# Two-layer trunk with windowed attention, recurrences, cross-attention and feed-forward blocks

A Trainium2 kernel in Tile, and a series of changes to it. Each change is traced through the code, then its result is given.

Activations stay in SBUF as `X`, with features on partitions and 288 tokens (256 prompt, 32 sample) along the free dimension. Each block starts with `norm_prep`, which splits the gained input into `xh` and `xl` and returns the inverse RMS as `rbc`; projections run as three TensorE matmuls on high and low parts in `mm3`. Attention and recurrence chains are Python generators that `tick` advances during projections, after every fourth `k`, so that their ScalarE, VectorE and GpSimd work is traced among the matmuls. Tiles come from tagged pools with a fixed number of slots (`s5` 15, `g` 8, `m1` 8, `sm` 4 PSUM banks). Dependency tracking supplies every semaphore, and a slot returns to its tag once all accessors of its tile are done.

## The inputs

The reference program's inputs, by name, type and shape:

~~~text
x_prompt: float32 [1, 256, 1024]
x_sample: float32 [8, 4, 1024]
cache_swa_k: float32 [2, 8, 128, 2, 64]
cache_swa_v: float32 [2, 8, 128, 2, 64]
state_lru_h: float32 [2, 8, 512]
state_lru_conv: float32 [2, 8, 3, 512]
state_gla_s: float32 [2, 8, 4, 64, 128]
cache_mem_k: float32 [2, 8, 256, 4, 128]
cache_mem_v: float32 [2, 8, 256, 4, 128]
state_ffn_conv: float32 [2, 8, 2, 5632]
mem_prompt: float32 [1, 256, 1024]
norm_mix_g: float32 [2, 1024]
w_in: float32 [2, 1024, 6416]
swa_qn_g: float32 [2, 64]
swa_kn_g: float32 [2, 64]
swa_sink: float32 [2, 8]
lru_conv_w: float32 [2, 4, 512]
lru_conv_b: float32 [2, 512]
lru_wa: float32 [2, 8, 64, 64]
lru_ba: float32 [2, 512]
lru_wx: float32 [2, 8, 64, 64]
lru_bx: float32 [2, 512]
lru_lambda: float32 [2, 512]
gla_wa2: float32 [2, 16, 256]
gla_ba: float32 [2, 256]
gla_on_g: float32 [2, 128]
w_branch_a: float32 [2, 512, 1024]
w_branch_b: float32 [2, 512, 1024]
w_branch_c: float32 [2, 512, 1024]
w_out: float32 [2, 1024, 1024]
norm_x_g: float32 [2, 1024]
norm_mem_g: float32 [2, 1024]
x_wq: float32 [2, 1024, 512]
x_wk: float32 [2, 1024, 512]
x_wv: float32 [2, 1024, 512]
x_qn_g: float32 [2, 128]
x_kn_g: float32 [2, 128]
x_wo: float32 [2, 512, 1024]
norm_ffn_g: float32 [2, 1024]
ffn_w_up: float32 [2, 1024, 5632]
ffn_conv_w: float32 [2, 3, 5632]
ffn_conv_b: float32 [2, 5632]
ffn_w_down: float32 [2, 2816, 1024]
~~~

## The kernel

This version passes the check below. Parts that the changes do not touch are left out, as marked.

~~~python
from contextlib import ExitStack
import numpy as np
import concourse.bass as bass
import concourse.tile as tile
from concourse import mybir
from concourse._compat import with_exitstack
F32 = mybir.dt.float32
F32R = mybir.dt.float32r
I32 = mybir.dt.int32
AF = mybir.ActivationFunctionType
ALU = mybir.AluOpType
AX = mybir.AxisListType
P = 128
L = 2
D = 1024
KD = D // P
NP_ = 256
NB = 8
NS = 4
T = NP_ + NB * NS
TB = 96
EPS = 1e-6
NEG = -1e30
I_Q, I_K, I_V, I_XB, I_YB, I_QC, I_KC, I_VC, I_RC, I_G = 0, 4, 5, 6, 10, 14, 16, 18, 22, 26
N_IN = I_G + 24
FT = 22
C_GM, C_GX, C_GF, C_GMEM = 0, 8, 16, 24
C_QN, C_KN, C_SKP, C_SKS = 32, 33, 34, 42
C_LCW, C_LCB, C_LBA, C_LBX, C_LAM = 43, 59, 63, 67, 71
C_GBA, C_GON, C_XQN, C_XKN = 75, 77, 78, 79
C_FCW, C_FCB = 80, 212
C_QNP = 256
N_PRM = 257
FIRST = 5000
AHEAD = 600
RATE = [
    dict(swa=2, gla=2), dict(swa=4, gla=2), dict(swa=4, gla=2), dict(swa=4, gla=2), dict(swa=4, gla=2.5),
    dict(swa=4, gla=3, lru=3), dict(swa=4, gla=3, lru=3), dict(swa=4, gla=3, lru=3),
    dict(gla=3, lru=3), dict(gla=3, lru=4), dict(gla=4), dict(gla=4),
]
_CONST = dict(ident=P, one32=32, two32=32, ones=1, perm=P, sel=4 * P, rc=T, rs=T, m0=P, m1=2 * P, ms=132, mb=2 * NB, gm=P,
              gs=32, rst=T, kb=NB)
N_URGENT = P + 65
_OFF = {}
N_CONST = 0
for _k, _n in _CONST.items():
    _OFF[_k] = N_CONST
    N_CONST += _n
WL = 3 + NP_ + NB * 7
WO = WL - 3
WF = 2 + NP_ + NB * 6
WFO = WF - 2
@with_exitstack
def trunk(ctx: ExitStack, tc: tile.TileContext, a: dict):
    nc = tc.nc
    V, A, PE, G = nc.vector, nc.scalar, nc.tensor, nc.gpsimd
    cp = ctx.enter_context(tc.tile_pool(name="cp", bufs=1))
    wp = ctx.enter_context(tc.tile_pool(name="wp", bufs=4))
    sp = ctx.enter_context(tc.tile_pool(name="sp", bufs=15))
    kp = ctx.enter_context(tc.tile_pool(name="kp", bufs=5))
    gp = ctx.enter_context(tc.tile_pool(name="gp", bufs=8))
    tp = ctx.enter_context(tc.tile_pool(name="tp", bufs=3))
    mp = ctx.enter_context(tc.tile_pool(name="mp", bufs=2, space=bass.MemoryType.PSUM))
    ps_ = ctx.enter_context(tc.tile_pool(name="ps", bufs=4, space=bass.MemoryType.PSUM))
    uid, loads = [0], [0]
    def nm(s):
        uid[0] += 1
        return f"{s}{uid[0]}"
    def s5(dt=F32):
        return sp.tile([P, 4 * WL], dt, tag="s5", name=nm("s5"))
    def s5t(dt=F32):
        return s5(dt)[:, : 4 * T].rearrange("p (k t) -> p k t", t=T)
    def s5v(n, w, dt=F32):
        return s5(dt)[:, : n * w].rearrange("p (k t) -> p k t", t=w)
    def s4(n, w):
        return kp.tile([P, 1024], F32, tag="s4", name=nm("s4"))[:, : n * w].rearrange("p (k t) -> p k t", t=w)
    def sm(shape, tag, bufs=3, dt=F32):
        return tp.tile(shape, dt, tag=tag, bufs=bufs, name=nm(tag))
    def m1(n=T, dt=F32):
        return tp.tile([P, T], dt, tag="m1", bufs=8, name=nm("m1"))[:, :n]
    def g2(w):
        return gp.tile([P, 2, WF], F32, tag="g", name=nm("g")).rearrange("p k t -> p (k t)")[:, :w]
    def psm():
        return ps_.tile([P, 512], F32, tag="sm", name=nm("sm"))
    def pmm():
        return mp.tile([P, 2, 512], F32, tag="mm", name=nm("mm"))
    X = cp.tile([P, KD, T], F32, name="X")
    prm = cp.tile([P, L, N_PRM], F32, name="prm")
    cst = cp.tile([P, N_CONST], F32, name="cst")
    with tc.high_priority(FIRST):
        warm = cp.tile([P, 2], F32, name="warm")
        V.memset(warm, 0.0)
        A.activation(warm[:, 1:2], warm[:, 0:1], AF.Exp)
        nc.sync.dma_start(prm[:, 0, :KD], a["prm"][:, 0, :KD])
        nc.sync.dma_start(X[:, 0:2, :], a["x"][:, 0:2, :])
# ... lines 96 to 101 left out
    nc.sync.dma_start(prm[:, 1], a["prm"][:, 1])
    def cc(k, rows=P):
        return cst[0:rows, _OFF[k] : _OFF[k] + _CONST[k]]
    ident = cc("ident")
    ones = cc("ones")
    xh = cp.tile([P, KD, T], F32R, name="xh")
    xl = cp.tile([P, KD, T], F32R, name="xl")
    sp8 = cp.tile([P, L, 4], F32, name="sp8")
    rm = cp.tile([P, 2], F32, name="rm")
    rmb = cp.tile([P, NP_], F32, name="rmb")
    def weights(src, ahead=AHEAD):
        n = src.shape[1]
        loads[0] += 1
        with tc.high_priority(FIRST * 3 // 4 if loads[0] == 1 else ahead):
            st = wp.tile([P, 1024], F32, tag="wst", bufs=4, name=nm("wst"))
            hi = wp.tile([P, 1024], F32R, tag="whi", bufs=3, name=nm("whi"))
            lo = wp.tile([P, 1024], F32R, tag="wlo", bufs=3, name=nm("wlo"))
            nc.sync.dma_start(st[:, :n], src)
            A.copy(hi[:, :n], st[:, :n])
            V.tensor_sub(lo[:, :n], st[:, :n], hi[:, :n].bitcast(F32))
        return hi, lo
    pace = dict(rates={}, chains={}, credit={})
    def tick():
        for c, n in pace["rates"].items():
            if c in pace["chains"]:
                pace["credit"][c] = pace["credit"].get(c, 0.0) + n / 4
                while pace["credit"][c] >= 1:
                    pace["credit"][c] -= 1
                    pace["chains"][c].step(1)
    def mm3(out, wh, wl, bh, bl, first, last):
        PE.matmul(out, wh, bh, start=first, stop=False)
        PE.matmul(out, wh, bl, start=False, stop=False)
        PE.matmul(out, wl, bh, start=False, stop=last)
    def proj(out, src, nk, bh, bl):
        hi, lo = weights(src)
        for k in range(nk):
            w = slice(k * P, (k + 1) * P)
            mm3(out, hi[:, w], lo[:, w], bh(k), bl(k), k == 0, k == nk - 1)
            if k % 4 == 3:
                tick()
    def split(hi, lo, src):
        A.copy(hi, src)
        V.tensor_sub(lo, src, hi.bitcast(F32))
    def rsqrt(ss, shape, scale):
        n = int(np.prod(shape[1:]))
        def t_(tag):
            t = sm([P, 32], tag)[: shape[0], :n]
            return t if len(shape) == 2 else t.rearrange("p (a b) -> p a b", a=shape[1])
        v, y, t = t_("rv"), t_("ry"), t_("rt")
        V.tensor_scalar(v, ss, scale, EPS, ALU.mult, ALU.add)
        V.tensor_scalar(y.bitcast(I32), v.bitcast(I32), -0.5, 1597463007.0, ALU.mult, ALU.add)
        for _ in range(3):
            V.tensor_mul(t, y, y)
            V.scalar_tensor_tensor(t, t, -0.5, v, ALU.mult, ALU.mult)
            V.scalar_tensor_tensor(y, t, 1.5, y, ALU.add, ALU.mult)
        return y
    def flip(src, n, bw):
        pt = psm()
        for b in range(n):
            PE.transpose(pt[:bw, b * P : (b + 1) * P], src[:, b * bw : (b + 1) * bw], ident)
        return pt[:bw, : n * P].rearrange("p (b j g) -> p b j g", j=4, g=32)
    def norm_prep(l, col):
        pss = psm()
        for k in range(KD):
            g = prm[:, l, col + k : col + k + 1]
            A.activation(xh[:, k, :], X[:, k, :], AF.Copy, scale=g)
            V.scalar_tensor_tensor(xl[:, k, :], X[:, k, :], g, xh[:, k, :].bitcast(F32), ALU.mult, ALU.subtract)
        for k in range(KD):
            sq = m1()
            if loads[0]:
                A.activation(sq, X[:, k, :], AF.Square)
            else:
                G.tensor_mul(sq, X[:, k, :], X[:, k, :])
            q = 32 * (k % 4)
            PE.matmul(pss[q : q + 32, :T], cc("one32"), sq, start=(k < 4), stop=(k >= 4), skip_group_check=True)
        ss = m1()
        A.copy(ss, pss[:, :T])
        pt = flip(ss, 3, TB)
        sr = sm([P, 3], "sr")[:TB]
        V.tensor_reduce(sr, pt[:, :, :, 0], AX.X, ALU.add)
        r = rsqrt(sr, [TB, 3], 1.0 / D)
        pb = psm()
        for b in range(3):
            PE.transpose(pb[:, b * TB : (b + 1) * TB], r[:, b : b + 1].to_broadcast([TB, P]), ident[:TB, :TB])
        rbc = sm([P, T], "rbc", 2)
        A.copy(rbc, pb[:, :T])
        return rbc
    def bc(ap, n):
        return ap.unsqueeze(1).to_broadcast([ap.shape[0], n, ap.shape[1]])
    def head_norm(src, n, ng, scale, nt=T, bw=TB):
        sq = s5()[:, : n * nt].rearrange("p (j t) -> p j t", t=nt)
        A.activation(sq, src, AF.Square)
        pss = psm()
        for j in range(n):
            PE.matmul(pss[32 * j : 32 * j + 32, :nt], cc("one32") if ng == 1 else cc("two32"), sq[:, j], start=True,
                      stop=True, skip_group_check=True)
        yield
        ss = m1(nt)
        A.copy(ss[: 32 * n], pss[: 32 * n, :nt])
        nb = nt // bw
        pt = psm()
        for b in range(nb):
            PE.transpose(pt[:bw, b * P : b * P + 32 * n], ss[: 32 * n, b * bw : (b + 1) * bw], ident[: 32 * n, : 32 * n])
        yield
        cols = pt[:bw, : nb * P].rearrange("p (b j g) -> p b j g", j=4, g=32)[:, :, :n, :ng]
        v = sm([P, 32], "rc")[:bw, : nb * n * ng]
        V.tensor_copy(v.rearrange("p (b j g) -> p b j g", j=n, g=ng), cols)
        r = rsqrt(v, [bw, nb * n * ng], scale)
        yield
        return r
    def spread(r, n, j):
        pb = psm()
        for b in range(3):
            o = b * n + j
            PE.transpose(pb[:, b * TB : (b + 1) * TB], r[:, o : o + 1].to_broadcast([TB, P]), ident[:TB, :TB])
        return pb[:, :T]
    def spread2(r, n):
        pr = psm()
        for b in range(3):
            PE.transpose(pr[: 2 * n, b * TB : (b + 1) * TB], r[:, b * 2 * n : (b + 1) * 2 * n], ident[:TB, :TB])
        rows = m1()[: 2 * n]
        A.copy(rows, pr[: 2 * n, :T])
        def on_rows(j):
            pb = psm()
            PE.matmul(pb[:, :T], cc("sel", 2 * n)[:, j * P : (j + 1) * P], rows, start=True, stop=True)
            return pb[:, :T]
        return on_rows
    def sample(ap):
        return ap.rearrange("p (b s) -> p b s", s=NS)
    def diag(ap):
        return ap.rearrange("p h (b x) -> p h b x", x=36)[:, :, :, :NS]
    def derived():
        lam = prm[:, :, C_LAM : C_LAM + 4]
        e_ = sm([P, L, 4], "sl0", 1)
        d_ = sm([P, L, 4], "sl1", 1)
        q_ = sm([P, L, 4], "sl2", 1)
        A.activation(e_, lam, AF.Abs)
        A.activation(e_, e_, AF.Exp, scale=-1.0)
        V.tensor_scalar(d_, e_, 2.0, None, ALU.add)
        V.reciprocal(d_, d_)
        V.tensor_mul(d_, e_, d_)
        V.tensor_mul(q_, d_, d_)
        V.tensor_scalar(e_, q_, 1.0 / 17.0, None, ALU.mult)
        for n in (15, 13, 11, 9, 7, 5, 3):
            V.scalar_tensor_tensor(e_, e_, 1.0 / n, q_, ALU.add, ALU.mult)
        V.scalar_tensor_tensor(e_, e_, 1.0, d_, ALU.add, ALU.mult)
        V.tensor_scalar(d_, lam, -1.0, 0.0, ALU.mult, ALU.max)
        V.tensor_scalar(e_, e_, -16.0, None, ALU.mult)
        V.scalar_tensor_tensor(sp8, d_, -8.0, e_, ALU.mult, ALU.add)
    def swa(l, Q, KV):
        kf, vf = KV[:, 0, :], KV[:, 1, :]
        pv = psm()
        for b in range(2):
            PE.transpose(pv[:, b * P : (b + 1) * P], vf[:, b * P : (b + 1) * P], ident)
        PE.transpose(pv[:32, 2 * P : 3 * P], vf[:, NP_:T], ident)
        vt = m1(2 * P).rearrange("p (b d) -> p b d", d=P)
        vs = m1(P)[:32]
        A.copy(vt, pv[:, : 2 * P].rearrange("p (b d) -> p b d", d=P))
        A.copy(vs, pv[:32, 2 * P : 3 * P])
        sq = s5t()
        A.activation(sq, Q, AF.Square)
        pq = psm()
        for b in range(2):
            for j in range(4):
                o = b * 8 + j * 2
                PE.matmul(pq[:, o : o + 2], sq[:, j, b * P : (b + 1) * P], cc("two32")[:, :2], start=True, stop=True)
        sblk = m1(2 * P)
        G.memset(sblk, 0.0)
        sb5 = sblk.rearrange("p (b v j s) -> p b v j s", b=NB, v=2, j=4)
        for kv in range(2):
            rows = slice(kv * 64, kv * 64 + 64)
            G.tensor_copy(sb5[rows, :, kv, :, :], sq[rows, :, NP_:T].rearrange("p j (b s) -> p b j s", s=NS))
        for g in range(2):
            PE.matmul(pq[:, 16 + g : 17 + g], sblk[:, g * P : (g + 1) * P], ones, start=True, stop=True)
        rk = yield from head_norm(KV[:, 0:1, :], 1, 2, 1.0 / 64)
        k_rows = spread2(rk, 1)
        rq = rsqrt(pq[:, :18], [P, 18], 1.0 / 64)
        rqs = sm([P, 2], "rqs", 1)
        rqh = sm([P, 2, 2, 4], "rqh", 1)
        V.tensor_scalar(rqh, rq[:, :16].rearrange("p (b j v) -> p b v j", b=2, v=2), 0.125, None, ALU.mult)
        V.tensor_scalar(rqs, rq[:, 16:18], 0.125, None, ALU.mult)
        yield
        qc, qs_ = m1(), m1()
        V.tensor_scalar(qc, cc("rc"), prm[:, l, C_QN : C_QN + 1], None, ALU.mult)
        V.tensor_scalar(qs_, cc("rs"), prm[:, l, C_QNP : C_QNP + 1], None, ALU.mult)
        def rope(x, c, s):
            pr = psm()
            PE.matmul(pr[:, :T], cc("perm"), x, start=True, stop=True)
            t = m1()
            V.tensor_mul(t, pr[:, :T], s)
            V.tensor_mul(x, x, c)
            V.tensor_add(x, x, t)
        V.scalar_tensor_tensor(kf, kf, prm[:, l, C_KN : C_KN + 1], k_rows(0), ALU.mult, ALU.mult)
        rope(kf, cc("rc"), cc("rs"))
        yield
        for j in range(4):
            rope(Q[:, j, :], qc, qs_)
            yield
        oh, ol = s5t(F32R), s5t(F32R)
        for blk in range(2):
            nk = P * (blk + 1)
            qs = slice(blk * P, (blk + 1) * P)
            sink = prm[:, l, C_SKP : C_SKP + 8]
            mask = cc("m1") if blk else cc("m0")
            mx = sm([P, 8], "mx")
            den = sm([P, 8], "den")
            es = sm([P, 8], "es")
            pp = []
            for kv in range(2):
                rows = slice(kv * 64, kv * 64 + 64)
                pt = s5v(4, 2 * P)
                pp.append(pt)
                hb = 2 if blk else 4
                for j0 in range(0, 4, hb):
                    pscore = psm()
# ... lines 317 to 319 left out
                    for j in range(j0, j0 + hb):
                        sc = pscore[:, (j - j0) * nk : (j - j0 + 1) * nk]
                        V.tensor_tensor_reduce(out=pt[:, j, :nk], in0=sc, in1=mask,
                                               scale=rqh[:, blk, kv, j : j + 1], scalar=-3e38, op0=ALU.add,
                                               op1=ALU.max, accum_out=mx[:, kv * 4 + j : kv * 4 + j + 1])
                    yield
            V.tensor_tensor(mx, mx, sink, ALU.max)
            V.tensor_sub(es, sink, mx)
            V.tensor_scalar(mx, mx, -1.0, None, ALU.mult)
            A.activation(es, es, AF.Exp)
            for kv in range(2):
                for j in range(4):
                    h = kv * 4 + j
                    A.activation(pp[kv][:, j, :nk], pp[kv][:, j, :nk], AF.Exp, bias=mx[:, h : h + 1],
                                 accum_out=den[:, h : h + 1])
                yield
            V.tensor_add(den, den, es)
            V.reciprocal(den, den)
            po = psm()
            for kv in range(2):
# ... lines 340 to 343 left out
                ptt = s5v(2, 4 * P)
                for kb in range(blk + 1):
                    ptr = psm()
                    for j in range(4):
                        PE.transpose(ptr[:, j * P : (j + 1) * P], pp[kv][:, j, kb * P : (kb + 1) * P], ident)
                    if kb == 0:
                        A.copy(ptt[:, kb, :], ptr)
                    else:
                        V.tensor_copy(ptt[:, kb, :], ptr)
                    yield
                for kb in range(blk + 1):
                    PE.matmul(po[rows, :], vt[:, kb, rows], ptt[:, kb, :], start=(kb == 0), stop=(kb == blk))
                yield
            pov = po.rearrange("p (j t) -> p j t", t=P)
            A.copy(oh[:, :, qs], pov)
            V.tensor_sub(ol[:, :, qs], pov, oh[:, :, qs].bitcast(F32))
            yield
# ... lines 361 to 363 left out
        nc.sync.dma_start(vc, a["swav"][l])
        qblk = m1(2 * P)
        G.memset(qblk, 0.0)
        qblk = qblk.rearrange("p (b v j s) -> p b v j s", b=NB, v=2, j=4)
# ... lines 368 to 373 left out
        for b in range(NB):
            r = 32 * (b % 4)
            o = 132 * (b // 4)
            PE.matmul(pscore[r : r + 32, o : o + 132], qblk[:, b].rearrange("p v j s -> p (v j s)"), ks[:, b, :],
                      start=True, stop=True)
        pt = m1(264).rearrange("p (g k) -> p g k", k=132)
        mx = sm([P, 8], "mx")[:, :2]
        den = sm([P, 8], "den")[:, :2]
        es = sm([P, 8], "es")[:, :2]
        for g in range(2):
            V.tensor_tensor_reduce(out=pt[:, g, :], in0=pscore[:, g * 132 : g * 132 + 132], in1=cc("ms"),
                                   scale=rqs[:, g : g + 1], scalar=-3e38, op0=ALU.add, op1=ALU.max, accum_out=mx[:, g : g + 1])
        yield
# ... lines 387 to 438 left out
        def s5w():
            return s5v(4, WL)[:, :, :WO]
# ... lines 441 to 670 left out
    def mem_load(l):
        mh = [s5v(4, NP_, F32R), s5v(4, NP_, F32R)]
        ml = [s5v(4, NP_, F32R), s5v(4, NP_, F32R)]
        pss = psm() if l == 0 else None
        for b in range(2):
            with tc.high_priority(AHEAD):
                raw = wp.tile([P, KD, P], F32, tag="wst", bufs=4, name=nm("raw"))
                nc.sync.dma_start(raw, a["mem"][b])
            bs = slice(b * P, (b + 1) * P)
            for k in range(KD):
                g = prm[:, l, C_GMEM + k : C_GMEM + k + 1]
                hi = mh[k // 4][:, k % 4, bs]
                A.activation(hi, raw[:, k], AF.Copy, scale=g)
                V.scalar_tensor_tensor(ml[k // 4][:, k % 4, bs], raw[:, k], g, hi.bitcast(F32), ALU.mult, ALU.subtract)
            if l == 0:
                sq = s5v(KD, P)
                A.activation(sq, raw, AF.Square)
                for k in range(KD):
                    q = 32 * (k % 4)
                    PE.matmul(pss[q : q + 32, bs], cc("one32"), sq[:, k], start=(k < 4 and b == 0), stop=(k >= 4),
                              skip_group_check=True)
        if l == 0:
            ss = m1(NP_)
            A.copy(ss, pss[:, :NP_])
            pt = flip(ss, 2, P)
            sr = sm([P, 3], "sr")[:, :2]
            V.tensor_reduce(sr, pt[:, :, :, 0], AX.X, ALU.add)
            V.tensor_copy(rm, rsqrt(sr, [P, 2], 1.0 / D))
            pb = psm()
            for b in range(2):
                PE.transpose(pb[:, b * P : (b + 1) * P], rm[:, b : b + 1].to_broadcast([P, P]), ident)
            A.copy(rmb, pb[:, :NP_])
        return mh, ml
    def mem_k(l, mh, ml):
        km = s5v(4, NP_)
        for h in (0, 2):
            pm = pmm()
            for i in range(2):
                proj(pm[:, i, :NP_], a["wk"][l, h + i], KD, lambda k: mh[k // 4][:, k % 4], lambda k: ml[k // 4][:, k % 4])
            with tc.high_priority(AHEAD):
                V.tensor_mul(km[:, h : h + 2], pm[:, :, :NP_], bc(rmb, 2))
        return km
    def mem_k_norm(l, km):
        r = run(head_norm(km, 4, 1, 1.0 / P, NP_, P))
        for h in (0, 2):
            pb = psm()
            for i in range(2):
                for b in range(2):
                    PE.transpose(pb[:, i * NP_ + b * P : i * NP_ + b * P + P],
                                 r[:, b * 4 + h + i : b * 4 + h + i + 1].to_broadcast([P, P]), ident)
            V.scalar_tensor_tensor(km[:, h : h + 2], km[:, h : h + 2], prm[:, l, C_XKN : C_XKN + 1],
                                   pb.rearrange("p (h t) -> p h t", t=NP_), ALU.mult, ALU.mult)
        G.dma_start(a["o_mk"][l], km)
# ... lines 724 to 751 left out
                mm3(pm[:, i, :T], hi, lo, bh(k), bl(k), k == 0, k == nk_all - 1)
            with tc.high_priority(AHEAD):
                V.tensor_add(X[:, m : m + 2], X[:, m : m + 2], pm[:, :, :T])
            if out is not None:
                nc.sync.dma_start(out[:, m : m + 2], X[:, m : m + 2])
    def load_kc(l, b):
        kc = s4(4, NP_) if b < 5 else s5v(4, NP_)
        nc.sync.dma_start(kc, a["mk"][l, b])
        return kc
    def load_vc(l, b, new):
        if new is g2:
            vc = [g2(512), g2(512)]
        else:
            t = s4(2, 512)
            vc = [t[:, 0], t[:, 1]]
        for m in range(2):
            nc.sync.dma_start(vc[m], a["mv"][l, b, :, m])
        return vc
    def cross(l, mh, ml, kcs, vcs):
        rbc = norm_prep(l, C_GX)
        km = mem_k(l, mh, ml)
        mem_k_norm(l, km)
        Q, sq, qp = s5t(), s5t(), s5t()
        G.memset(qp, 0.0)
        sqs = m1(P)
        for h in (0, 2):
            pm = pmm()
            for i in range(2):
                proj(pm[:, i, :T], a["wq"][l, h + i], KD, lambda k: xh[:, k, :], lambda k: xl[:, k, :])
            hs = slice(h, h + 2)
            with tc.high_priority(AHEAD):
                V.tensor_mul(Q[:, hs], pm[:, :, :T], bc(rbc, 2))
            A.activation(sq[:, hs], Q[:, hs], AF.Square)
            A.activation(Q[:, hs], Q[:, hs], AF.Copy, scale=prm[:, l, C_XQN : C_XQN + 1])
            G.tensor_copy(sqs.rearrange("p (h t) -> p h t", h=4)[:, hs], sq[:, hs, NP_:T])
            G.tensor_copy(diag(qp)[:, hs], Q[:, hs, NP_:T].rearrange("p h (b s) -> p h b s", s=NS))
        pq = psm()
        for b in range(2):
            for h in range(4):
                PE.matmul(pq[:, b * 4 + h : b * 4 + h + 1], sq[:, h, b * P : (b + 1) * P], ones, start=True, stop=True)
        PE.matmul(pq[:, 8:9], sqs, ones, start=True, stop=True)
        A.activation(warm[:, 1:2], sq[:, 3, :1], AF.Exp, scale=0.0)
        r = rsqrt(pq[:, :9], [P, 9], 1.0 / P)
        rq = sm([P, 9], "rq9", 1)
        V.tensor_scalar(rq, r, P ** -0.5, None, ALU.mult)
        vm = s5v(2, 512)
        mem_v(l, 0, vm, psm(), mh, ml)
        pst, pmv = psm(), psm()
        for b in range(NB):
            for h in range(4):
                PE.matmul(pst[32 * h : 32 * h + 32, :NP_], qp[:, h, 32 * b : 32 * b + 32], kcs[b][:, h], start=(b == 0),
                          stop=(b == NB - 1), skip_group_check=True)
        vcs = vcs + [load_vc(l, b, s4) for b in range(4, NB)]
        ptt = [s5v(4, NP_), s5v(4, NP_)]
        pts, nmx, den = [], [], []
        def scores(b):
            ts = slice(b * P, (b + 1) * P)
            pt = s5v(4, NP_)
            mx = sm([P, 8], "mx")[:, :4]
            dn = sm([P, 8], "den")[:, :4]
            pts.append(pt)
            den.append(dn)
            pm = pmm()
            for h in range(4):
                PE.matmul(pm[:, h // 2, (h % 2) * NP_ : (h % 2 + 1) * NP_], Q[:, h, ts], km[:, h], start=True, stop=True)
            ps3 = pm.rearrange("p i (h t) -> p (i h) t", t=NP_)
            f = rq[:, 4 * b : 4 * b + 4]
            for h in (0, 2):
                V.tensor_reduce(mx[:, h : h + 2], ps3[:, h : h + 2], AX.X, ALU.max, negate=True)
            V.tensor_mul(mx, mx, f)
            for h in range(4):
                A.activation(pt[:, h], ps3[:, h], AF.Exp, bias=mx[:, h : h + 1], scale=f[:, h : h + 1],
                             accum_out=dn[:, h : h + 1])
        def flips(b):
            ts = slice(b * P, (b + 1) * P)
            pt, dn = pts[b], den[b]
            V.reciprocal(dn, dn)
            for h in range(4):
                V.tensor_scalar(pt[:, h], pt[:, h], dn[:, h : h + 1], None, ALU.mult)
            for m in range(2):
                ptr = psm()
                for h in range(4):
                    PE.transpose(ptr[:, h * P : (h + 1) * P], pt[:, h, m * P : (m + 1) * P], ident)
                dst = ptt[m][:, :, ts]
                src = ptr.rearrange("p (h t) -> p h t", t=P)
                if m:
                    V.tensor_copy(dst, src)
                else:
                    A.copy(dst, src)
        pss = m1(2 * P)
        mx1 = sm([P, 8], "mx")[:, :1]
        dn1 = sm([P, 8], "den")[:, :1]
        V.tensor_reduce(mx1, pst[:, :NP_], AX.X, ALU.max, negate=True)
        V.tensor_mul(mx1, mx1, rq[:, 8:9])
        A.activation(pss, pst[:, :NP_], AF.Exp, bias=mx1, scale=rq[:, 8:9], accum_out=dn1)
        scores(0)
        V.reciprocal(dn1, dn1)
        V.tensor_scalar(pss, pss, dn1, None, ALU.mult)
        scores(1)
        ptr = psm()
        pp = [s5t(), s5t()]
        for m in range(2):
            G.memset(pp[m], 0.0)
            PE.transpose(ptr[:, m * P : (m + 1) * P], pss[:, m * P : (m + 1) * P], ident)
        for m in range(2):
            V.tensor_copy(diag(pp[m]), ptr[:, m * P : (m + 1) * P].rearrange("p (h b s) -> p h b s", b=NB, s=NS))
# ... lines 858 to 863 left out
        for b in range(NB):
            vcb = vcs[b]
            for m in range(2):
                for h in range(4):
                    PE.matmul(po[32 * h : 32 * h + 32, :P], pp[m][:, h, 32 * b : 32 * b + 32],
                              vcb[m][:, h * P : (h + 1) * P], start=(b == 0 and m == 0), stop=(b == NB - 1 and m == 1),
                              skip_group_check=True)
        os = m1(P)
        A.copy(os, po[:, :P])
        ptr = psm()
        PE.transpose(ptr[:, :P], os, ident)
# ... lines 875 to 883 left out
        for m in range(0, KD, 2):
            hi, lo = weights(a["wo"][l, m // 2], 0 if m == 2 else AHEAD)
            pm = pmm()
            for i in range(2):
# ... lines 888 to 892 left out
    def ffn(l):
        rbc = norm_prep(l, C_GF)
        fhist = s5()[:, : 4 * FT * NB].rearrange("p (f b s) -> p f b s", b=NB, s=2)
        fout = s5()[:, : 2 * FT * (2 + 2 * NB)].rearrange("p (f b) -> p f b", b=2 + 2 * NB)
        nc.sync.dma_start(fhist, a["fconv"][l])
        hh = [s5t(F32R) for _ in range(6)]
        hl = [s5t(F32R) for _ in range(6)]
        for c in range(FT):
# ... lines 901 to 903 left out
            u = gp.tile([P, 2, WF], F32, tag="g", name=nm("u"))
# ... lines 905 to 913 left out
            y = gp.tile([P, 2, WF], F32, tag="g", name=nm("y"))
# ... lines 915 to 930 left out
    def run(gen):
        while True:
            try:
                next(gen)
            except StopIteration as e:
                return e.value
    class Chain:
        def __init__(self, gen):
            self.gen, self.out, self.done = gen, None, False
        def step(self, n):
            for _ in range(n):
                if self.done:
                    return
                try:
                    next(self.gen)
                except StopIteration as e:
                    self.out, self.done = e.value, True
        def finish(self):
            while not self.done:
                self.step(1)
            return self.out
    def mixers(l):
        rbc = norm_prep(l, C_GM)
        chains, got = {}, {}
        def win(i, n):
            pm = pmm()
            for j in range(n):
                proj(pm[:, j, :T], a["win"][l, i + j], KD, lambda k: xh[:, k, :], lambda k: xl[:, k, :])
            return pm
        def plain(i, n, dst):
            pm = win(i, n)
            with tc.high_priority(AHEAD):
                V.tensor_mul(dst, pm[:, :n, :T], bc(rbc, n))
        pace["chains"] = chains
        pace["credit"] = {}
        def rate(i):
            pace["rates"] = RATE[i]
        Q, KV = s5t(), s5t()
# ... lines 969 to 1024 left out
        def gate(x, r):
            rate(r)
            for m in range(0, KD, 2):
                pm = win(I_G + (m // 2) * 6 + x * 2, 2)
                g = gp.tile([P, 2, WF], F32, tag="g", name=nm("g"))[:, :, :T]
                with tc.high_priority(AHEAD):
                    V.tensor_mul(g, pm[:, :, :T], bc(rbc, 2))
                A.activation(g, g, AF.Sigmoid)
                gates[x, m] = g
        bh = [s5t(F32R), s5t(F32R)]
        bl = [s5t(F32R), s5t(F32R)]
        def branch(x, r):
            oh, ol = chains[("swa", "lru", "gla")[x]].finish()
            rate(r)
            for m in range(0, KD, 2):
# ... lines 1040 to 1049 left out
                if x:
                    V.tensor_add(acc[m], acc[m], g)
                else:
                    acc[m] = g
                if x == 2:
# ... lines 1055 to 1064 left out
        kcs = [load_kc(l, b) for b in range(NB)]
        vcs = [load_vc(l, b, g2) for b in range(4)]
        residual(lambda m: [a["wout"][l, m]], (KD,), lambda k: bh[k // 4][:, k % 4], lambda k: bl[k // 4][:, k % 4])
        return mh, ml, kcs, vcs
# ... lines 1069 to 1071 left out
_OUTS = dict(
# ... lines 1073 to 1076 left out
def _constants():
    c = np.zeros((P, N_CONST), np.float32)
    def put(k, x):
        x = np.asarray(x, np.float32)
        c[: x.shape[0], _OFF[k] : _OFF[k] + _CONST[k]] = x
    inv = np.float32(500000.0) ** (-np.arange(8, dtype=np.float32) * np.float32(2.0) / np.float32(16))
    pos = np.concatenate([np.arange(NP_), np.tile(2048 + np.arange(NS), NB)]).astype(np.float32)
    ang = (inv[:, None].astype(np.float32) * pos[None, :]).astype(np.float32)
    rc, rs = np.ones((P, T)), np.zeros((P, T))
    pm = np.zeros((P, P))
    for v in (0, 64):
        rc[v : v + 8], rc[v + 8 : v + 16] = np.cos(ang), np.cos(ang)
        rs[v : v + 8], rs[v + 8 : v + 16] = -np.sin(ang), np.sin(ang)
        for d in range(8):
            pm[v + d + 8, v + d] = 1
            pm[v + d, v + d + 8] = 1
    put("rc", rc)
    put("rs", rs)
    put("perm", pm)
    put("ident", np.eye(P))
    b2 = np.zeros((P, 32))
    b2[:64, 0] = 1
    b2[64:, 1] = 1
    put("two32", b2)
    put("one32", np.ones((P, 32)))
    put("ones", np.ones((P, 1)))
    i, j = np.arange(P)[:, None], np.arange(2 * P)[None, :]
    put("m0", np.where(j[:, :P] <= i, 0.0, NEG))
    rel = i + P - j
    put("m1", np.where((rel >= 0) & (rel <= P), 0.0, NEG))
    s, j = (np.arange(P) % NS)[:, None], np.arange(132)[None, :]
    rel = s + P - j
    put("ms", np.where((rel >= 0) & (rel <= P), 0.0, NEG))
    p = np.arange(P)[:, None, None]
    b, g = np.arange(NB)[None, None, :], np.arange(2)[None, :, None]
    put("mb", (b == g * 4 + p // 32).reshape(P, 2 * NB))
    s, t = np.arange(P)[:, None], np.arange(P)[None, :]
    put("gm", (s // 32 == t // 32) & (s <= t))
    s, t = s[:32], t[:, :32]
    put("gs", (s // 4 == t // 4) & (s <= t))
    rst = np.ones((1, T))
    rst[0, 0:NP_:32] = 0
    rst[0, NP_:T:NS] = 0
    put("rst", np.repeat(rst, P, 0))
    put("kb", np.arange(32)[:, None] // NS == np.arange(NB)[None, :])
    r, cidx = np.arange(8)[:, None, None], np.arange(P)[None, None, :]
    put("sel", (r == 2 * np.arange(4)[None, :, None] + cidx // 64).reshape(8, 4 * P))
    return c
def _tiles(w, ck):
    l, k, n = w.shape
    return w.reshape(l, k // P, P, n // ck, ck).transpose(0, 3, 2, 1, 4).reshape(l, n // ck, P, k // P * ck)
def _cols(x):
    return x.reshape(L, -1, P).transpose(2, 0, 1)
def _lay(i):
    d = {}
    x = np.concatenate([i["x_prompt"].reshape(NP_, D), i["x_sample"].reshape(NB * NS, D)], 0)
    d["x"] = x.reshape(T, KD, P).transpose(2, 1, 0)
    d["mem"] = i["mem_prompt"].reshape(2, P, KD, P).transpose(0, 3, 2, 1)
    d["cst"] = _constants()
    prm = np.zeros((P, L, N_PRM), np.float32)
    def put(c, x):
        prm[:, :, c : c + x.shape[2]] = x
    put(C_GM, _cols(i["norm_mix_g"]))
    put(C_GX, _cols(i["norm_x_g"]))
    put(C_GF, _cols(i["norm_ffn_g"]))
    put(C_GMEM, _cols(i["norm_mem_g"]))
    put(C_QN, _cols(np.tile(i["swa_qn_g"], (1, 2))))
    qp = i["swa_qn_g"]
    put(C_QNP, _cols(np.tile(np.concatenate([qp[:, 8:16], qp[:, :8], qp[:, 16:]], 1), (1, 2))))
    put(C_KN, _cols(np.tile(i["swa_kn_g"], (1, 2))))
    put(C_SKP, np.tile(i["swa_sink"][None], (P, 1, 1)))
    put(C_SKS, np.tile(np.repeat(i["swa_sink"], NS, axis=1), (1, 4)).T[:, :, None])
# ... lines 1149 to 1162 left out
    cut = np.cumsum([512, 128, 128, 512, 512, 256, 256, 512, 512, 16, D, D])
    q, k, v, xb, yb, qc, kc, vc, rc, ac, ga, gb, gc = np.split(w, cut, axis=2)
    def perm(z, axis):
        s = z.shape
        z = z.reshape(s[:axis] + (2, 4, 64) + s[axis + 1 :])
        return np.swapaxes(z, axis, axis + 1).reshape(s)
    ac = np.concatenate([ac, np.zeros((L, D, 16), np.float32)], axis=2)
    d["wac"] = _tiles(ac, 32).reshape(L, P, KD, 32)
    gates = np.stack([g.reshape(L, D, 4, 2 * P) for g in (ga, gb, gc)], axis=3).reshape(L, D, 3 * D)
    w = np.concatenate([perm(q, 2), k, v, xb, yb, qc, kc, vc, rc, gates], axis=2)
    d["win"] = _tiles(w, P)
    br = np.stack([_tiles(z, 256) for z in (perm(i["w_branch_a"], 1), i["w_branch_b"], i["w_branch_c"])], 1)
# ... lines 1175 to 1201 left out
def _unlay(r):
# ... lines 1203 to 1212 left out
    gp = r["o_gp"].transpose(0, 2, 1, 3).reshape(L, 1, 4, 64, P)
    gs = r["o_gs"].transpose(0, 2, 3, 1, 4).reshape(L, NB, 4, 64, P)
    mk = r["o_mk"].transpose(0, 3, 2, 1).reshape(L, 1, NP_, 4, P)
    mv = r["o_mv"].transpose(0, 2, 1, 3).reshape(L, 1, NP_, 4, P)
    fc = r["o_fc"].reshape(L, P, FT, 2, 2 + 2 * NB).transpose(0, 4, 3, 2, 1).reshape(L, 2 + 2 * NB, 2 * FT * P)
    fp, fs = fc[:, None, :2], fc[:, 2:].reshape(L, NB, 2, 2 * FT * P)
    out = (yp, ys, kp, vp, lhp, lcp, gp, mk, mv, fp, ks, vs, lhs, lcs, gs, fs)
    return tuple(np.ascontiguousarray(z) for z in out)
def kernel(**inputs):
# ... lines 1222 to 1226 left out
    for k, v in arrays.items():
        aps[k] = nc.dram_tensor(f"in_{k}", v.shape, mybir.dt.from_np(v.dtype), kind="ExternalInput").ap()
    for k, s in _OUTS.items():
        aps[k] = nc.dram_tensor(k, s, F32, kind="ExternalOutput").ap()
# ... lines 1231 to 1235 left out
~~~

## The check

Each version is built for the chip and then run in the instruction-level simulator with its race detector on. The run must end, and the outputs must be finite and agree with the reference within bounds. A version can fail by a data race (a PSUM bank conflict among them), a semaphore race, a deadlock, NaN or inf, wrong values, a read of memory that it has not written, or a refusal by the build. The simulator fills memory that was never written with NaN and refuses most reads of bytes that still belong to an earlier tile. Tile gives a tile its slot at its first write; tiles of one tag take their slots in the order in which the code first writes them, while other ready work may be reordered; a deadlock over slots is found when the kernel is built.

## Change 1, to the kernel above

~~~diff
--- before.py
+++ after.py
@@ -261,10 +261,10 @@
         sq = s5t()
         A.activation(sq, Q, AF.Square)
         pq = psm()
-        for b in range(2):
-            for j in range(4):
-                o = b * 8 + j * 2
-                PE.matmul(pq[:, o : o + 2], sq[:, j, b * P : (b + 1) * P], cc("two32")[:, :2], start=True, stop=True)
+        for j in range(4):
+            PE.matmul(pq[32 * j : 32 * j + 32, :NP_], cc("two32"), sq[:, j, :NP_], start=True, stop=True, skip_group_check=True)
+        ss = m1(NP_)
+        A.copy(ss, pq[:, :NP_])
         sblk = m1(2 * P)
         G.memset(sblk, 0.0)
         sb5 = sblk.rearrange("p (b v j s) -> p b v j s", b=NB, v=2, j=4)
~~~

The change replaces the eight narrow matmuls that fill `pq[:, :16]` in `swa` with four `two32` matmuls writing one 32-partition band of `pq` per `j`, and copies the result into a new tile `ss`. Two things are to be checked: whether `pq[:, :18]` holds per-token head sums in the order `rsqrt` and `rqh` expect, and whether the copy into `ss` precedes the matmuls into `pq[:, 16:18]`.

`two32` has ones in column 0 for rows 0-63 and in column 1 for rows 64-127, and zeros in its other 30 columns. As stationary operand it puts the sums of half `v` on partition `32 * j + v`, one column per token, and zeros on the band's other 30 partitions. `rqh` takes column `b * 8 + 2 * j + v` and `scale=rqh[:, blk, kv, j : j + 1]` applies it with the query token on the partition. On 120 of 128 partitions `rsqrt` therefore sees 0, forms `EPS` = 1e-6 and yields 1000, so the scale is 125; the other eight partitions hold sums of tokens 0 to 15.

`A.copy(ss, pq[:, :NP_])` reads columns 16 and 17, which the `pq[:, 16 + g : 17 + g]` matmuls write later in the code. That overlap is a tracked write-after-read, so the copy comes first. By the Trainium skill's "PSUM — Partial Sum Buffer", a starting matmul clears bits, not data, so columns 0-15 stay banded. `rqs` is right for samples; nearly every prompt score in `swa` is scaled wrongly.

Verdict: it gives wrong values.

Result: the version gave wrong values.

~~~text
output 0 (1, 256, 1024): relative error 4.180e-01 (under 2e-2 is asked for); farthest at (0, 87, 41): 9.748466491699219 for -7.231740951538086
output 1 (8, 4, 1024): relative error 5.084e-06 (under 2e-2 is asked for); farthest at (7, 2, 682): -0.9656473398208618 for -0.9654979109764099
output 2 (2, 1, 128, 2, 64): relative error 1.278e-01 (under 2e-2 is asked for); farthest at (1, 0, 27, 1, 53): 8.068004608154297 for 3.7213339805603027
output 3 (2, 1, 128, 2, 64): relative error 1.293e-01 (under 2e-2 is asked for); farthest at (1, 0, 27, 1, 47): -0.46243828535079956 for 1.3281527757644653
output 4 (2, 1, 512): relative error 1.125e-01 (under 2e-2 is asked for); farthest at (1, 0, 272): -2.4056508541107178 for -2.835710048675537
[cut]
~~~

## Change 2, to the kernel above

~~~diff
--- before.py
+++ after.py
@@ -166,14 +166,11 @@
             g = prm[:, l, col + k : col + k + 1]
             A.activation(xh[:, k, :], X[:, k, :], AF.Copy, scale=g)
             V.scalar_tensor_tensor(xl[:, k, :], X[:, k, :], g, xh[:, k, :].bitcast(F32), ALU.mult, ALU.subtract)
-        for k in range(KD):
-            sq = m1()
-            if loads[0]:
-                A.activation(sq, X[:, k, :], AF.Square)
-            else:
-                G.tensor_mul(sq, X[:, k, :], X[:, k, :])
-            q = 32 * (k % 4)
-            PE.matmul(pss[q : q + 32, :T], cc("one32"), sq, start=(k < 4), stop=(k >= 4), skip_group_check=True)
+        for k in range(0, KD, 2):
+            sq = g2(2 * T)
+            A.activation(sq, X[:, k : k + 2, :], AF.Square)
+            G.tensor_add(sq[:, :T], sq[:, :T], sq[:, T:])
+            PE.matmul(pss[16 * k : 16 * k + 32, :T], cc("one32"), sq[:, :T], start=True, stop=True, skip_group_check=True)
         ss = m1()
         A.copy(ss, pss[:, :T])
         pt = flip(ss, 3, TB)
~~~

The change makes `norm_prep` square two slices of `X` at a time into a `g2` tile, add the halves on GpSimd, and issue one matmul per pair into its own band of `pss`. Two things are to be checked: whether the four bands of `pss` together hold every slice's squares, and whether tag `g` has a slot for each `sq` at every call of `norm_prep`.

`16 * k` for `k` = 0, 2, 4, 6 is 0, 32, 64, 96, and the `G.tensor_add` leaves the squares of slices `k` and `k + 1` summed in `sq[:, :T]`. The four bands fill 128 partitions, and `V.tensor_reduce` over `pt[:, :, :, 0]` adds them, so all eight slices are counted.

`vcs = [load_vc(l, b, g2) for b in range(4)]` near the end of `mixers` makes two `g2(512)` tiles per `b`, eight in all, each first written by its DMA. Pool `gp` has `bufs=8`. `mixers` returns them, and `cross`, which takes them as an argument, opens with `norm_prep(l, C_GX)`; its first `sq` is the ninth claim on `g`.

Those eight tiles are freed only after the matmuls into `po` read `vcb[m]`. The same matmuls read `pp[m]`, made from `pss`, from `pst`, from `qp`, from `Q`, which `bc(rbc, 2)` scales. `rbc` is what `norm_prep` returns after its matmul on `sq`. With 8 held and 0 free, `sq` waits for readers that wait for `sq`.

Verdict: it deadlocks.

Result: the version deadlocked.

~~~text
DeadlockException: Deadlock detected!
Tile s4560_3807 (needed by I-3808, InstDMACopy from kernel.py::765) is waiting for a slot of tag 's4' of pool 'kp' (bufs=5); all of that tag's slots are held by s4445_3038, s4446_3040, s4447_3042, s4448_3044, s4449_3046.
Tile g490_3335 (needed by I-3336, InstActivation from kernel.py::171) is waiting for a slot of tag 'g' of pool 'gp' (bufs=8); all of that tag's slots are held by g453_3054, g454_3055, g455_3058, g456_3059, g457_3062, g458_3063, g459_3066, g460_3067.
Tile whi584_3875 (needed by I-3878, InstTensorCopy from kernel.py::120) is waiting for a slot of tag 'whi' of pool 'wp' (bufs=3); all of that tag's slots are held by whi553_3712, whi556_3718, whi581_3869.
[cut]
~~~

## Change 3, to the kernel above

~~~diff
--- before.py
+++ after.py
@@ -39,7 +39,7 @@
     dict(gla=3, lru=3), dict(gla=3, lru=4), dict(gla=4), dict(gla=4),
 ]
 _CONST = dict(ident=P, one32=32, two32=32, ones=1, perm=P, sel=4 * P, rc=T, rs=T, m0=P, m1=2 * P, ms=132, mb=2 * NB, gm=P,
-              gs=32, rst=T, kb=NB)
+              gs=32, rst=T, kb=NB, dg=32)
 N_URGENT = P + 65
 _OFF = {}
 N_CONST = 0
@@ -166,14 +166,11 @@
             g = prm[:, l, col + k : col + k + 1]
             A.activation(xh[:, k, :], X[:, k, :], AF.Copy, scale=g)
             V.scalar_tensor_tensor(xl[:, k, :], X[:, k, :], g, xh[:, k, :].bitcast(F32), ALU.mult, ALU.subtract)
-        for k in range(KD):
-            sq = m1()
-            if loads[0]:
-                A.activation(sq, X[:, k, :], AF.Square)
-            else:
-                G.tensor_mul(sq, X[:, k, :], X[:, k, :])
-            q = 32 * (k % 4)
-            PE.matmul(pss[q : q + 32, :T], cc("one32"), sq, start=(k < 4), stop=(k >= 4), skip_group_check=True)
+        for k in range(0, KD, 2):
+            sq = g2(2 * T)
+            A.activation(sq, X[:, k : k + 2, :], AF.Square)
+            G.tensor_add(sq[:, :T], sq[:, :T], sq[:, T:])
+            PE.matmul(pss[16 * k : 16 * k + 32, :T], cc("one32"), sq[:, :T], start=True, stop=True, skip_group_check=True)
         ss = m1()
         A.copy(ss, pss[:, :T])
         pt = flip(ss, 3, TB)
@@ -261,21 +258,26 @@
         sq = s5t()
         A.activation(sq, Q, AF.Square)
         pq = psm()
-        for b in range(2):
-            for j in range(4):
-                o = b * 8 + j * 2
-                PE.matmul(pq[:, o : o + 2], sq[:, j, b * P : (b + 1) * P], cc("two32")[:, :2], start=True, stop=True)
+        for j in range(4):
+            PE.matmul(pq[32 * j : 32 * j + 32, :NP_], cc("two32"), sq[:, j, :NP_], start=True, stop=True, skip_group_check=True)
+        ss = m1(NP_)
+        A.copy(ss, pq[:, :NP_])
         sblk = m1(2 * P)
         G.memset(sblk, 0.0)
         sb5 = sblk.rearrange("p (b v j s) -> p b v j s", b=NB, v=2, j=4)
         for kv in range(2):
             rows = slice(kv * 64, kv * 64 + 64)
             G.tensor_copy(sb5[rows, :, kv, :, :], sq[rows, :, NP_:T].rearrange("p j (b s) -> p b j s", s=NS))
+        pq = flip(ss, 2, P)
+        pg = psm()
+        rv = sm([P, 32], "rc")[:, :18]
+        V.tensor_copy(rv[:, :16].rearrange("p (b j v) -> p b j v", b=2, j=4), pq[:, :, :, :2])
         for g in range(2):
-            PE.matmul(pq[:, 16 + g : 17 + g], sblk[:, g * P : (g + 1) * P], ones, start=True, stop=True)
+            PE.matmul(pg[:, g : 1 + g], sblk[:, g * P : (g + 1) * P], ones, start=True, stop=True)
+        V.tensor_copy(rv[:, 16:18], pg[:, :2])
         rk = yield from head_norm(KV[:, 0:1, :], 1, 2, 1.0 / 64)
         k_rows = spread2(rk, 1)
-        rq = rsqrt(pq[:, :18], [P, 18], 1.0 / 64)
+        rq = rsqrt(rv, [P, 18], 1.0 / 64)
         rqs = sm([P, 2], "rqs", 1)
         rqh = sm([P, 2, 2, 4], "rqh", 1)
         V.tensor_scalar(rqh, rq[:, :16].rearrange("p (b j v) -> p b v j", b=2, v=2), 0.125, None, ALU.mult)
@@ -773,7 +775,6 @@
         mem_k_norm(l, km)
         Q, sq, qp = s5t(), s5t(), s5t()
         G.memset(qp, 0.0)
-        sqs = m1(P)
         for h in (0, 2):
             pm = pmm()
             for i in range(2):
@@ -783,15 +784,19 @@
                 V.tensor_mul(Q[:, hs], pm[:, :, :T], bc(rbc, 2))
             A.activation(sq[:, hs], Q[:, hs], AF.Square)
             A.activation(Q[:, hs], Q[:, hs], AF.Copy, scale=prm[:, l, C_XQN : C_XQN + 1])
-            G.tensor_copy(sqs.rearrange("p (h t) -> p h t", h=4)[:, hs], sq[:, hs, NP_:T])
             G.tensor_copy(diag(qp)[:, hs], Q[:, hs, NP_:T].rearrange("p h (b s) -> p h b s", s=NS))
-        pq = psm()
-        for b in range(2):
-            for h in range(4):
-                PE.matmul(pq[:, b * 4 + h : b * 4 + h + 1], sq[:, h, b * P : (b + 1) * P], ones, start=True, stop=True)
-        PE.matmul(pq[:, 8:9], sqs, ones, start=True, stop=True)
-        A.activation(warm[:, 1:2], sq[:, 3, :1], AF.Exp, scale=0.0)
-        r = rsqrt(pq[:, :9], [P, 9], 1.0 / P)
+        pss = psm()
+        for h in range(4):
+            PE.matmul(pss[32 * h : 32 * h + 32, :T], cc("one32"), sq[:, h], start=True, stop=True, skip_group_check=True)
+        ss, sqs = m1(), sm([P, 32], "rv")
+        A.copy(ss, pss[:, :T])
+        A.activation(warm[:, 1:2], ss[:, :1], AF.Exp, scale=0.0)
+        v = sm([P, 32], "rc")[:, :9]
+        pt = flip(ss, 2, P)
+        V.tensor_copy(v[:, :8].rearrange("p (b j) -> p b j", b=2), pt[:, :, :, 0])
+        V.tensor_tensor_reduce(out=sqs, in0=ss[:, NP_:T], in1=cc("dg"), scale=1.0, scalar=0.0, op0=ALU.mult, op1=ALU.add,
+                               accum_out=v[:, 8:9])
+        r = rsqrt(v, [P, 9], 1.0 / P)
         rq = sm([P, 9], "rq9", 1)
         V.tensor_scalar(rq, r, P ** -0.5, None, ALU.mult)
         vm = s5v(2, 512)
@@ -1118,6 +1123,7 @@
     rst[0, 0:NP_:32] = 0
     rst[0, NP_:T:NS] = 0
     put("rst", np.repeat(rst, P, 0))
+    put("dg", np.arange(P)[:, None] % 32 == np.arange(32)[None, :])
     put("kb", np.arange(32)[:, None] // NS == np.arange(NB)[None, :])
     r, cidx = np.arange(8)[:, None, None], np.arange(P)[None, None, :]
     put("sel", (r == 2 * np.arange(4)[None, :, None] + cidx // 64).reshape(8, 4 * P))
~~~

The change pairs the squares of `norm_prep` in `g2` tiles and computes the prompt query sums of `swa` and the query sums of `cross` as wide matmuls, followed by `flip` and, for the samples in `cross`, a `dg` mask reduction. Two things are to be checked: whether `rv` and `v` keep the column order that `rqh` and `rq` read, and whether each `sq` in `norm_prep` can obtain a `g` slot.

`flip(ss, 2, P)` puts the token on the partition and band `j`, row `g` at `(b j g)`; keeping `g` 0 and 1 fills `rv` at `b * 8 + 2 * j + v`, and `pg` fills columns 16 and 17, the order `rqh` and `rqs` slice. In `cross`, `v[:, :8]` is `4 * b + h`, as `rq[:, 4 * b : 4 * b + 4]` reads. `dg` keeps column `p % 32`, so `v[:, 8:9]` on partition `32 * h + s` is sample `s` of head `h`, the row layout of `pst`. Both orders hold.

`load_vc(l, b, g2)` for four `b` in `mixers` first writes 4 x 2 = 8 tiles of tag `g`, and `gp` has `bufs=8`. `cross` receives them and starts with `norm_prep(l, C_GX)`, whose `sq = g2(2 * T)` needs a ninth slot.

The holders end with the `vcb[m]` matmuls into `po`. These need `pp[m]`, hence `pss`, `pst`, `qp`, `Q`, and so `rbc`, which `norm_prep` derives from the matmul on `sq`. All 8 slots wait on the tile that waits for one of them, and the circle closes.

Verdict: it deadlocks.

Result: the version deadlocked.

~~~text
DeadlockException: Deadlock detected!
Tile s4567_3813 (needed by I-3814, InstDMACopy from kernel.py::770) is waiting for a slot of tag 's4' of pool 'kp' (bufs=5); all of that tag's slots are held by s4449_3043, s4450_3045, s4451_3047, s4452_3049, s4453_3051.
Tile g494_3340 (needed by I-3341, InstActivation from kernel.py::171) is waiting for a slot of tag 'g' of pool 'gp' (bufs=8); all of that tag's slots are held by g457_3059, g458_3060, g459_3063, g460_3064, g461_3067, g462_3068, g463_3071, g464_3072.
Tile whi591_3881 (needed by I-3884, InstTensorCopy from kernel.py::120) is waiting for a slot of tag 'whi' of pool 'wp' (bufs=3); all of that tag's slots are held by whi560_3718, whi563_3724, whi588_3875.
[cut]
~~~

## Change 4, to the kernel above

~~~diff
--- before.py
+++ after.py
@@ -39,7 +39,7 @@
     dict(gla=3, lru=3), dict(gla=3, lru=4), dict(gla=4), dict(gla=4),
 ]
 _CONST = dict(ident=P, one32=32, two32=32, ones=1, perm=P, sel=4 * P, rc=T, rs=T, m0=P, m1=2 * P, ms=132, mb=2 * NB, gm=P,
-              gs=32, rst=T, kb=NB)
+              gs=32, rst=T, kb=NB, dg=32)
 N_URGENT = P + 65
 _OFF = {}
 N_CONST = 0
@@ -166,14 +166,11 @@
             g = prm[:, l, col + k : col + k + 1]
             A.activation(xh[:, k, :], X[:, k, :], AF.Copy, scale=g)
             V.scalar_tensor_tensor(xl[:, k, :], X[:, k, :], g, xh[:, k, :].bitcast(F32), ALU.mult, ALU.subtract)
-        for k in range(KD):
-            sq = m1()
-            if loads[0]:
-                A.activation(sq, X[:, k, :], AF.Square)
-            else:
-                G.tensor_mul(sq, X[:, k, :], X[:, k, :])
-            q = 32 * (k % 4)
-            PE.matmul(pss[q : q + 32, :T], cc("one32"), sq, start=(k < 4), stop=(k >= 4), skip_group_check=True)
+        for k in range(0, KD, 2):
+            sq = s5()[:, : 2 * T]
+            A.activation(sq, X[:, k : k + 2, :], AF.Square)
+            G.tensor_add(sq[:, :T], sq[:, :T], sq[:, T:])
+            PE.matmul(pss[16 * k : 16 * k + 32, :T], cc("one32"), sq[:, :T], start=True, stop=True, skip_group_check=True)
         ss = m1()
         A.copy(ss, pss[:, :T])
         pt = flip(ss, 3, TB)
@@ -261,21 +258,26 @@
         sq = s5t()
         A.activation(sq, Q, AF.Square)
         pq = psm()
-        for b in range(2):
-            for j in range(4):
-                o = b * 8 + j * 2
-                PE.matmul(pq[:, o : o + 2], sq[:, j, b * P : (b + 1) * P], cc("two32")[:, :2], start=True, stop=True)
+        for j in range(4):
+            PE.matmul(pq[32 * j : 32 * j + 32, :NP_], cc("two32"), sq[:, j, :NP_], start=True, stop=True, skip_group_check=True)
+        ss = m1(NP_)
+        A.copy(ss, pq[:, :NP_])
         sblk = m1(2 * P)
         G.memset(sblk, 0.0)
         sb5 = sblk.rearrange("p (b v j s) -> p b v j s", b=NB, v=2, j=4)
         for kv in range(2):
             rows = slice(kv * 64, kv * 64 + 64)
             G.tensor_copy(sb5[rows, :, kv, :, :], sq[rows, :, NP_:T].rearrange("p j (b s) -> p b j s", s=NS))
+        pq = flip(ss, 2, P)
+        pg = psm()
+        rv = sm([P, 32], "rc")[:, :18]
+        V.tensor_copy(rv[:, :16].rearrange("p (b j v) -> p b j v", b=2, j=4), pq[:, :, :, :2])
         for g in range(2):
-            PE.matmul(pq[:, 16 + g : 17 + g], sblk[:, g * P : (g + 1) * P], ones, start=True, stop=True)
+            PE.matmul(pg[:, g : 1 + g], sblk[:, g * P : (g + 1) * P], ones, start=True, stop=True)
+        V.tensor_copy(rv[:, 16:18], pg[:, :2])
         rk = yield from head_norm(KV[:, 0:1, :], 1, 2, 1.0 / 64)
         k_rows = spread2(rk, 1)
-        rq = rsqrt(pq[:, :18], [P, 18], 1.0 / 64)
+        rq = rsqrt(rv, [P, 18], 1.0 / 64)
         rqs = sm([P, 2], "rqs", 1)
         rqh = sm([P, 2, 2, 4], "rqh", 1)
         V.tensor_scalar(rqh, rq[:, :16].rearrange("p (b j v) -> p b v j", b=2, v=2), 0.125, None, ALU.mult)
@@ -773,7 +775,6 @@
         mem_k_norm(l, km)
         Q, sq, qp = s5t(), s5t(), s5t()
         G.memset(qp, 0.0)
-        sqs = m1(P)
         for h in (0, 2):
             pm = pmm()
             for i in range(2):
@@ -783,15 +784,19 @@
                 V.tensor_mul(Q[:, hs], pm[:, :, :T], bc(rbc, 2))
             A.activation(sq[:, hs], Q[:, hs], AF.Square)
             A.activation(Q[:, hs], Q[:, hs], AF.Copy, scale=prm[:, l, C_XQN : C_XQN + 1])
-            G.tensor_copy(sqs.rearrange("p (h t) -> p h t", h=4)[:, hs], sq[:, hs, NP_:T])
             G.tensor_copy(diag(qp)[:, hs], Q[:, hs, NP_:T].rearrange("p h (b s) -> p h b s", s=NS))
-        pq = psm()
-        for b in range(2):
-            for h in range(4):
-                PE.matmul(pq[:, b * 4 + h : b * 4 + h + 1], sq[:, h, b * P : (b + 1) * P], ones, start=True, stop=True)
-        PE.matmul(pq[:, 8:9], sqs, ones, start=True, stop=True)
-        A.activation(warm[:, 1:2], sq[:, 3, :1], AF.Exp, scale=0.0)
-        r = rsqrt(pq[:, :9], [P, 9], 1.0 / P)
+        pss = psm()
+        for h in range(4):
+            PE.matmul(pss[32 * h : 32 * h + 32, :T], cc("one32"), sq[:, h], start=True, stop=True, skip_group_check=True)
+        ss, sqs = m1(), sm([P, 32], "rv")
+        A.copy(ss, pss[:, :T])
+        A.activation(warm[:, 1:2], ss[:, :1], AF.Exp, scale=0.0)
+        v = sm([P, 32], "rc")[:, :9]
+        pt = flip(ss, 2, P)
+        V.tensor_copy(v[:, :8].rearrange("p (b j) -> p b j", b=2), pt[:, :, :, 0])
+        V.tensor_tensor_reduce(out=sqs, in0=ss[:, NP_:T], in1=cc("dg"), scale=1.0, scalar=0.0, op0=ALU.mult, op1=ALU.add,
+                               accum_out=v[:, 8:9])
+        r = rsqrt(v, [P, 9], 1.0 / P)
         rq = sm([P, 9], "rq9", 1)
         V.tensor_scalar(rq, r, P ** -0.5, None, ALU.mult)
         vm = s5v(2, 512)
@@ -1118,6 +1123,7 @@
     rst[0, 0:NP_:32] = 0
     rst[0, NP_:T:NS] = 0
     put("rst", np.repeat(rst, P, 0))
+    put("dg", np.arange(P)[:, None] % 32 == np.arange(32)[None, :])
     put("kb", np.arange(32)[:, None] // NS == np.arange(NB)[None, :])
     r, cidx = np.arange(8)[:, None, None], np.arange(P)[None, None, :]
     put("sel", (r == 2 * np.arange(4)[None, :, None] + cidx // 64).reshape(8, 4 * P))
~~~

The change pairs the squares of `norm_prep` in `s5` tiles and computes the prompt query sums of `swa` and the query sums of `cross` as wide matmuls, followed by `flip` and, for the samples in `cross`, a `dg` mask reduction. Two things are to be checked: whether each `sq` in `norm_prep` can obtain an `s5` slot, and whether `rv` and `v` keep the column order that `rqh` and `rq` read.

Pool `sp` has `bufs=15` for tag `s5`, and `2 * T` = 576 fits its `4 * WL` = 1260 columns. `mixers(l)` and `ffn(l)` receive no tile, so every earlier `s5` tile has its readers earlier in the code than their `norm_prep`. `cross` receives `mh` and `ml`, four `s5v` tiles, and `kcs`, of which `b` = 5, 6, 7 are `s5v`; `vcs` arrives in `g`. That is 7 held and 8 left. Each of the four `sq` tiles is last read by its own `PE.matmul`, which needs nothing later, so every one obtains a slot.

`flip` puts tokens on partitions with columns `(b j g)`. Keeping `g` < 2 fills `rv` at `b * 8 + 2 * j + v`, and `pg` fills 16 and 17, as `rqh` and `rqs` slice. `v[:, :8]` is `4 * b + h`, matching `f`. `dg` is 1 where the column equals `p % 32`, so `v[:, 8:9]` on partition `32 * h + s` is that sample's sum, the same row as in `pst`. Both orders are kept. `rv` keeps one of the three `rc` slots across the yields of `head_norm`, whose own `v` takes one and is read by `rsqrt` before the next yield.

Verdict: it passes the check.

Result: the version passed the check.

## Change 5, on top of change 4

~~~diff
--- before.py
+++ after.py
@@ -268,16 +268,11 @@
         for kv in range(2):
             rows = slice(kv * 64, kv * 64 + 64)
             G.tensor_copy(sb5[rows, :, kv, :, :], sq[rows, :, NP_:T].rearrange("p j (b s) -> p b j s", s=NS))
-        pq = flip(ss, 2, P)
-        pg = psm()
-        rv = sm([P, 32], "rc")[:, :18]
-        V.tensor_copy(rv[:, :16].rearrange("p (b j v) -> p b j v", b=2, j=4), pq[:, :, :, :2])
         for g in range(2):
-            PE.matmul(pg[:, g : 1 + g], sblk[:, g * P : (g + 1) * P], ones, start=True, stop=True)
-        V.tensor_copy(rv[:, 16:18], pg[:, :2])
+            PE.matmul(pq[:, 16 + g : 17 + g], sblk[:, g * P : (g + 1) * P], ones, start=True, stop=True)
         rk = yield from head_norm(KV[:, 0:1, :], 1, 2, 1.0 / 64)
         k_rows = spread2(rk, 1)
-        rq = rsqrt(rv, [P, 18], 1.0 / 64)
+        rq = rsqrt(pq[:, :18], [P, 18], 1.0 / 64)
         rqs = sm([P, 2], "rqs", 1)
         rqh = sm([P, 2, 2, 4], "rqh", 1)
         V.tensor_scalar(rqh, rq[:, :16].rearrange("p (b j v) -> p b v j", b=2, v=2), 0.125, None, ALU.mult)
~~~

The change removes `flip(ss, 2, P)`, `pg` and `rv` from `swa`, writes the two sample sums into `pq[:, 16:18]`, and passes `pq[:, :18]` to `rsqrt`. Two things are to be checked: whether tile `ss`, once it has no reader, gives back its `m1` slot, and whether `pq[:, :16]` holds the per-token sums in the layout that `rqh` takes from `rq`.

`A.copy(ss, pq[:, :NP_])` is now the only accessor of `ss`. A tile's release depends on its accessors alone, so the `m1` slot comes back when the copy ends. The copy reads columns 16 and 17 before the code's matmuls overwrite them, a tracked write-after-read. Nothing is stuck here.

`PE.matmul(pq[32 * j : 32 * j + 32, :NP_], cc("two32"), ...` leaves token sums along columns: partition `32 * j + v` holds head half `v` for all 256 tokens. `two32` has only columns 0 and 1 nonzero, so the other 120 partitions hold 0. The two later starting matmuls clear written-bits and not data, as the Trainium skill's "PSUM — Partial Sum Buffer" states, so columns 0-15 remain tokens 0 to 15 in bands.

`rqh` takes `rq[:, :16]` as `(b j v)` with the query token on the partition. On 120 partitions `rsqrt` turns 0 into 1 / sqrt(1e-6) = 1000 and the scale into 125; on eight it uses sums of tokens 0 to 15, the wrong token's in all but two entries. Prompt scores in `swa` are wrong, while `rqs` from columns 16 and 17 stays right.

Verdict: it gives wrong values.

Result: the version gave wrong values.

~~~text
output 0 (1, 256, 1024): relative error 4.180e-01 (under 2e-2 is asked for); farthest at (0, 87, 41): 9.748444557189941 for -7.231740951538086
output 1 (8, 4, 1024): relative error 5.074e-06 (under 2e-2 is asked for); farthest at (7, 2, 682): -0.9656469821929932 for -0.9654979109764099
output 2 (2, 1, 128, 2, 64): relative error 1.278e-01 (under 2e-2 is asked for); farthest at (1, 0, 27, 1, 53): 8.068004608154297 for 3.7213339805603027
output 3 (2, 1, 128, 2, 64): relative error 1.293e-01 (under 2e-2 is asked for); farthest at (1, 0, 27, 1, 47): -0.4624386429786682 for 1.3281527757644653
output 4 (2, 1, 512): relative error 1.125e-01 (under 2e-2 is asked for); farthest at (1, 0, 272): -2.4056506156921387 for -2.835710048675537
[cut]
~~~
